# A change to a kernel

A Trainium2 kernel in Tile for eight cores. Each change is traced through the code before it is run; then its result is given, and at the end why.

## The inputs

From the reference program:

~~~python
D_MODEL = 1024
BATCH = 1
SEQ = 1024
DEPTH = 1
CHUNK = 64
BLOCK_Q = 128
SB_HEADS = 8
SB_HEAD_DIM = 64
SB_WIDTH = SB_HEADS * SB_HEAD_DIM
DIFF_HEADS = 4
DIFF_HEAD_DIM = 64
DIFF_WIDTH = DIFF_HEADS * 2 * DIFF_HEAD_DIM
REL_BUCKETS = 32
REL_MAX_DIST = 128
D_FF = 4 * D_MODEL
N_BRANCHES = 2
IN_COLS = 3 * SB_WIDTH + 3 * DIFF_WIDTH + N_BRANCHES * D_MODEL
NORM_EPS = 1e-6
kernel_name = "hybrid_stickbreak_diffattn_block"
_drawn_inputs = setup_float32
def setup_float32(seed: int = 0) -> dict:
    key = jax.random.key(0)
    ks = jax.random.split(key, 20)
    f32 = jnp.float32
    def w(k, shape, fan_in):
        return jax.random.normal(k, shape, f32) * (fan_in ** -0.5)
    def gain(k, shape):
        return 1.0 + 0.02 * jax.random.normal(k, shape, f32)
    return {
        "x": jax.random.normal(ks[0], (BATCH, SEQ, D_MODEL), f32),
        "w_in": w(ks[1], (DEPTH, D_MODEL, IN_COLS), D_MODEL),
        "w_sb_out": w(ks[2], (DEPTH, SB_WIDTH, D_MODEL), SB_WIDTH),
        "w_diff_out": w(ks[3], (DEPTH, DIFF_WIDTH, D_MODEL), DIFF_WIDTH),
        "w_o": w(ks[4], (DEPTH, D_MODEL, D_MODEL), D_MODEL),
        "lambda_q1": 0.1 * jax.random.normal(ks[5], (DEPTH, DIFF_HEAD_DIM), f32),
        "lambda_k1": 0.1 * jax.random.normal(ks[6], (DEPTH, DIFF_HEAD_DIM), f32),
        "lambda_q2": 0.1 * jax.random.normal(ks[7], (DEPTH, DIFF_HEAD_DIM), f32),
        "lambda_k2": 0.1 * jax.random.normal(ks[8], (DEPTH, DIFF_HEAD_DIM), f32),
        "w_subln": gain(ks[9], (DEPTH, 2 * DIFF_HEAD_DIM)),
        "rel_bias": 0.5 * jax.random.normal(ks[10], (REL_BUCKETS, DIFF_HEADS), f32),
        "g_pre_mix": gain(ks[11], (DEPTH, D_MODEL)),
        "g_post_mix": gain(ks[12], (DEPTH, D_MODEL)),
        "g_pre_mlp": gain(ks[13], (DEPTH, D_MODEL)),
        "g_post_mlp": gain(ks[14], (DEPTH, D_MODEL)),
        "w_up": w(ks[15], (DEPTH, D_MODEL, D_FF), D_MODEL),
        "w_down": w(ks[16], (DEPTH, D_FF, D_MODEL), D_FF),
    }
def setup_float32(seed=0):
    import zlib
    import numpy as np
    out = dict(_drawn_inputs(seed))
    spreads = {}
    factors = {'lambda_q1': 64.0,
     'w_subln': 4.401,
     'g_post_mix': 10.551,
     'g_pre_mlp': 12.679,
     'g_post_mlp': 18.233}
    for name, (base, spread) in spreads.items():
        noise = np.random.default_rng([zlib.crc32(name.encode()), seed]).standard_normal(out[name].shape)
        drawn = base * np.exp(spread * noise) if base else spread * noise
        out[name] = __import__('jax').numpy.asarray(drawn.astype(out[name].dtype))
    for name, factor in factors.items():
        out[name] = (out[name] * factor).astype(out[name].dtype)
    return out
def setup_inputs():
    return {k: jnp.asarray(v).astype(jnp.bfloat16) for k, v in setup_float32(0).items()}
~~~

## The kernel

This version passes the check below. Parts that the changes do not touch are left out, as marked.

~~~python
import contextlib
import concourse.bass as bass
import concourse.tile as tile
from concourse import mybir
from concourse.libnrt import PhysicalAddress
from concourse.replica_groups import get_dma_mask_from_physical, logical_to_physical_core_id
F32 = mybir.dt.float32
BF = mybir.dt.bfloat16
AF = mybir.ActivationFunctionType
OP = mybir.AluOpType
AX = mybir.AxisListType
POOL = mybir.EngineType.Pool
ALL = [list(range(8))]
EPS = 1e-6
STARTS = [0, 1, 2, 3, 4, 5, 6, 7, 8, 12, 16, 23, 32, 46, 64, 91]
def input_shard_spec():
    return {
        "x": (None, ("core_a", "core_b", "hbm"), None),
        "rel_bias": (None, ("core_a", "core_b")),
        "w_up": (None, None, "hbm"),
        "w_down": (None, "hbm", None),
    }
def route(arm, rank):
# ... lines 24 to 26 left out
    return dict(pid=pa.pnc, routing_id=pa.rid, dma_engine_mask=mask), bin(mask).count("1")
def kernel(tc, ins, outs):
    nc = tc.nc
    out = outs[0]
    x = ins["x"]
    w_in = ins["w_in"]
# ... lines 33 to 35 left out
    with st:
        cst = st.enter_context(tc.sbuf_pool(name="cst", bufs=1))
        sm = st.enter_context(tc.sbuf_pool(name="sm", bufs=2))
        early = contextlib.ExitStack()
        wk = early.enter_context(tc.sbuf_pool(name="wk", bufs=2))
        ps = st.enter_context(tc.psum_pool(name="ps", bufs=1))
        dram = st.enter_context(tc.tile_pool(name="dram", bufs=1, space=bass.MemoryType.DRAM))
        def bank(shape, dt, name):
            return ps.tile(shape, dt, name=name, tag="bank", bufs=7)
# ... lines 45 to 51 left out
        dve.memset(epsc[:], EPS)
        xown = cst.tile([128, 1024], BF, name="xown")
        nc.sync.dma_start(out=xown[:], in_=x[0, :, :])
        gcol = cst.tile([17, 128], BF, name="gcol")
        nc.sync.dma_start(out=gcol[0:8, :], in_=ins["g_pre_mix"][0, :].rearrange("(k p) -> k p", p=128))
        nc.sync.dma_start(out=gcol[8:16, :], in_=ins["g_pre_mlp"][0, :].rearrange("(k p) -> k p", p=128))
        nc.sync.dma_start(out=gcol[16:17, :], in_=ins["w_subln"][0:1, :])
        pid = nc.partition_id()
        wA = cst.tile([128, 8, 128], BF, name="wA")
        wB = cst.tile([128, 8, 128], BF, name="wB")
        wV = cst.tile([128, 8, 128], BF, name="wV")
        def wcols(off, n):
# ... lines 64 to 73 stand in the diff
        wo = cst.tile([128, 8, 1024], BF, name="wo")
        wup = cst.tile([128, 8, 2048], BF, name="wup")
        gpostB = cst.tile([128, 1024], BF, name="gpostB")
        gpmB = cst.tile([128, 1024], BF, name="gpmB")
        lams = []
        for n in ("lambda_q1", "lambda_k1", "lambda_q2", "lambda_k2"):
            lt = cst.tile([128, 64], BF, name="l_" + n)
            lams.append((lt, ins[n][0:1, :].to_broadcast([128, 64])))
        queue = []
        paced = []
        def sync_dep(a, b):
            tc.add_manual_dep(a.ins, b.ins.name, mybir.DependencyInfo(mybir.DependencyClass.Sync, mybir.DependencyReason.DATA), reason="pace")
        def pload(dst, src, first=None):
            d = nc.sync.dma_start(out=dst, in_=src)
            if first is not None:
                sync_dep(d, first)
            if paced:
                tc.add_manual_dep(d.ins, paced[-1].ins.name, mybir.DependencyInfo(mybir.DependencyClass.NoSync, mybir.DependencyReason.DATA), reason="order")
            if len(paced) >= 3:
                sync_dep(d, paced[-3])
            paced.append(d)
            return d
# ... lines 96 to 114 stand in the diff
        nones = cst.tile([128, 128], BF, name="nones")
        pool.memset(nones[:], -1.0)
# ... lines 117 to 123 stand in the diff
            wb = bank([128, 512], F32, "wb")
            for _ in range(n):
                pe.matmul(wb[:], lhsT=zb[:, 0:128], rhs=zb[:], start=True, stop=True)
        qTs = cst.tile([128, 1024], BF, name="qTs")
        qTd = cst.tile([128, 1024], BF, name="qTd")
        dve.memset(qTs[64:128, :], 0.0)
        dve.memset(qTd[0:64, :], 0.0)
        kT = cst.tile([128, 1024], BF, name="kT")
        V = cst.tile([128, 3, 8, 64], BF, name="V")
        lcum = cst.tile([128, 1024], BF, name="lcum")
        dve.memset(lcum[:], 0.0)
        yps = ps.tile([128, 8, 64], F32, name="yps", tag="acc", bufs=1)
        def rms_rstd(ss, scale, name, bias=None, w=1):
            r = sm.tile([128, w], F32, name=name)
            act.activation(r[:], ss, AF.Ln, scale=scale, bias=epsc[:] if bias is None else bias)
            act.activation(r[:], r[:], AF.Exp, scale=-0.5)
# ... lines 140 to 145 left out
        warm(5)
        junk = wk.tile([128, 1024], BF, name="P", bufs=3)
        act.activation(junk[:], xown[:], AF.Square, accum_out=ss[:])
        r = rms_rstd(ss[:], 1.0 / 1024, "rstd")
        pt = [bank([128, n, 128], BF, "pt") for n in (4, 4)]
        gps = bank([128, 32], BF, "gps")
        for k in range(8):
            pe.transpose(pt[k // 4][:, k % 4, :], xown[:, 128 * k:128 * k + 128], ident[:])
            if k == 2:
                pe.transpose(gps[:, 0:17], gcol[:], ident[0:17, 0:17])
        gT = cst.tile([128, 17], BF, name="gT")
        dve.tensor_copy(gT[:], gps[:, 0:17])
        gTf = cst.tile([128, 16], F32, name="gTf")
# ... lines 159 to 185 stand in the diff
            dve.tensor_copy(tabf[:], tab0[:])
            dve.tensor_scalar(tab[:], tabf[:], tabf[0:1, 15:16], None, OP.subtract)
            gvec = cst.tile([1, 384], BF, name="gvec")
            dve.memset(gvec[:], 0.0)
            for b in range(16):
                lo = STARTS[b]
                hi = STARTS[b + 1] - 1 if b < 15 else 255
                if b < 15:
                    dve.tensor_copy(gvec[0:1, 255 - hi:255 - lo + 1], tab[0:1, b:b + 1].to_broadcast([1, hi - lo + 1]))
# ... lines 195 to 200 stand in the diff
            gap = gd[:]
            nc.gpsimd.dma_start(out=brev[:], in_=bass.AP(gap.tensor, gap.offset, [[1, 128], [1, 256]]))
            pool.memset(brev[64:128, 192:256], -1.0e30)
# ... lines 204 to 210 stand in the diff
        PRI = {
            ('qk', 0): -0.28, ('v', 0): -0.12, ('g', 0): 1.15, ('qk', 1): -0.37, ('v', 1): -0.31, ('g', 1): 0.75,
            ('qk', 2): -0.69, ('v', 2): -0.04, ('g', 2): 1.19, ('qk', 3): -0.59, ('v', 3): 0.46, ('g', 3): 1.6,
            ('df', 0): 0.56, ('sb', 0, 0): 0.53, ('sb', 0, 1): 0.52, ('df', 1): 0.43, ('sb', 1, 0): 0.5, ('sb', 1, 1): 0.49,
            ('df', 2): 0.54, ('sb', 2, 0): 0.47, ('sb', 2, 1): 0.49, ('df', 3): 0.54, ('sb', 3, 0): -0.31, ('sb', 3, 1): 0.24,
            ('df', 4): 0.75, ('sb', 4, 0): 14.78, ('sb', 4, 1): -0.13, ('df', 5): 0.44, ('sb', 5, 0): 13.36, ('sb', 5, 1): -0.39,
            ('df', 6): 0.26, ('sb', 6, 0): 8.72, ('sb', 6, 1): -0.35, ('df', 7): 0.13, ('sb', 7, 0): 10.8, ('sb', 7, 1): -0.32,
            'lam': 1.22, 'so': 1.29, 'vx': 0.72, 'm': 12.58, 'lc': 0.43, ('dd', 7): 0,
            ('dd', 4): 0, ('pt', 3): 1, ('lcp', 3, 0): 1, 'rl': 0.7, ('dd', 0): 1, ('lcp', 3, 1): 1,
            ('dd', 1): 1, ('dd', 2): 1, ('pt', 0): 0, ('pt', 2): 1, ('pt', 1): 0, ('lcp', 2, 1): 0,
            ('dd', 3): 0, ('lcp', 5, 1): 0, ('pt', 4): 0, ('lcp', 1, 0): 1, ('lcp', 2, 0): 0, ('dd', 6): 0,
# ... lines 222 to 226 left out
        done = {}
        units = []
        last = {}
        def op(eng, cost, need=(), alloc=None, free=None, sets=(), lat=0.25):
            return dict(eng=eng, cost=cost, need=need, alloc=alloc or {}, free=free or {}, sets=sets, lat=lat)
        def add(name, gen, t=0.0):
            units.append([PRI.get(name, 0.0), gen, next(gen), t])
        def run_units():
            while units:
                best = None
                for u in units:
                    o = u[2]
                    if any(k not in done for k in o["need"]) or any(len(slots[r]) < n for r, n in o["alloc"].items()):
                        continue
                    t = max([u[3], FREE.get(o["eng"], 0.0)] + [done[k] for k in o["need"]])
                    for r, n in o["alloc"].items():
# ... lines 243 to 249 left out
                for r, n in o["alloc"].items():
# ... lines 251 to 256 left out
                for k in o["sets"]:
                    done[k] = end + o["lat"]
                try:
                    u[2] = next(u[1])
                    u[3] = end + (0.12 if u[2]["eng"] == o["eng"] else o["lat"])
                except StopIteration:
                    units.remove(u)
        PC = 0.0005
        def AC(n):
            return 0.07 + 0.00083 * n
        def DC(n):
# ... lines 268 to 281 stand in the diff
            def v2(tile_, lo):
                return tile_[lo:lo + 64, c0:c0 + 256].rearrange("p (t c) -> p t c", t=2)
            yield op("dve", DC(256), sets=[("q", 2 * p), ("q", 2 * p + 1)])
            dve.scalar_tensor_tensor(v2(qTs, 0), pq[0:64], 0.125, rs[0:64], OP.mult, OP.mult)
            yield op("dve", DC(256), sets=[("k", 2 * p), ("k", 2 * p + 1)])
            dve.tensor_tensor(kT[:, c0:c0 + 256].rearrange("p (t c) -> p t c", t=2), pk, rs, OP.mult)
# ... lines 288 to 312 stand in the diff
            if PRI.get(("lcp", j, c), 0) > 0:
                yield op("pool", 0.15 + 0.0019 * n, need=need, sets=[("lc", j, c)])
                pool.tensor_tensor(lcum[:, lo:hi], lcum[:, lo:hi], L[:, :n], OP.add)
            else:
                yield op("dve", 0.07 + 0.00055 * n, need=need, sets=[("lc", j, c)])
                dve.tensor_tensor(lcum[:, lo:hi], lcum[:, lo:hi], L[:, :n], OP.add)
        def u_stick(j, c):
            lo, hi = max(128 * j, 512 * c), 512 * c + 512
            n = hi - lo
            qn = [("q", t) for t in range(lo // 128, hi // 128)]
            diag = lo == 128 * j
            yield op("pe", (n + 128 * diag) * PC, need=[("k", j)] + qn, alloc={"bank": 1, "sb": 1})
            z = bank([128, 512], F32, "z")
            pe.matmul(z[:, :n], lhsT=kT[:, 128 * j:128 * j + 128], rhs=qTs[:, lo:hi], start=True, stop=True)
            if diag:
                pe.matmul(z[:, 0:128], lhsT=ident[:], rhs=nmask[:], start=False, stop=True, skip_group_check=True)
            yield op("act", AC(n))
            e = wk.tile([128, 512], F32, name="e", bufs=6)
            act.activation(e[:, :n], z[:, :n], AF.Exp)
            yield op("act", AC(n), sets=[("ln", j, c)])
            last["ln"] = act.activation(e[:, :n], e[:, :n], AF.Ln, bias=1.0)
            yield op("dve", DC(n))
            L = wk.tile([128, 512], BF, name="L", bufs=6)
            dve.scalar_tensor_tensor(L[:, :n], z[:, :n], 20.0, e[:, :n], OP.max, OP.min)
            yield op("pe", n * PC)
            pe.matmul(z[:, :n], lhsT=ntri[:], rhs=L[:, :n], start=False, stop=True, skip_group_check=True)
            if j < 4 * c + 3:
                yield op("pe", n * PC, need=[("lc", j + 1, c)], sets=[("o1", j, c)])
                pe.matmul(z[:, :n], lhsT=nones[:], rhs=lcum[:, lo:hi], start=False, stop=True, skip_group_check=True)
            else:
                done[("o1", j, c)] = 0.0
            if j > 0:
                add("lc", u_lcum(j, c, L, lo, hi), FREE["pe"])
            yield op("act", AC(n), free={"bank": 1})
            w = wk.tile([128, 512], BF, name="w", bufs=6)
            act.activation(w[:, :n], z[:, :n], AF.Exp)
            first = (j, c) == (7, 1)
            yield op("pe", n // 128 * 64 * PC, need=[("v", j)] + ([] if first else [("pv", 7, 1)]), sets=[("pv", j, c)], free={"sb": 1})
            for a in range(n // 128):
                t = lo // 128 + a
                pe.matmul(yps[:, t, :], lhsT=w[:, 128 * a:128 * a + 128], rhs=V[:, 0, j, :], start=first, stop=(j == 0), skip_group_check=True)
        dsend = cst.tile([128, 8, 128], BF, name="dsend")
        def u_diff(t):
# ... lines 356 to 359 left out
            for i, (a, b) in enumerate(cks):
                yield op("pe", (b - a + 128) * PC, need=[("qd", t), ("bias",)] + [("k", j) for j in range(a // 128, b // 128)] + ([("s", t + 1)] if t < 7 else []), alloc={"bank": 1, "df": 1} if i == 0 else {"bank": 1}, sets=[("s", t)] if i == nc_ - 1 else [])
                s_ = bank([128, 512], F32, "s_")
                ss_.append(s_)
                pe.matmul(s_[:, :b - a], lhsT=qTd[:, 128 * t:128 * t + 128], rhs=kT[:, a:b], start=True, stop=True)
                for o in range(2):
                    kt = t - 1 + o
                    if a <= 128 * kt < b:
                        pe.matmul(s_[:, 128 * kt - a:128 * kt - a + 128], lhsT=jrev[:], rhs=brev[:, 128 * o:128 * o + 128], start=False, stop=True, skip_group_check=True)
            nm = sm.tile([128, 2], F32, name="nm", bufs=4)
            for i, (a, b) in enumerate(cks):
# ... lines 371 to 375 left out
            P = wk.tile([128, 1024], BF, name="P", bufs=3)
            l = sm.tile([128, 2], F32, name="l", bufs=4)
            rl = sm.tile([128, 1], F32, name="rl", bufs=4)
            for i, (a, b) in enumerate(cks):
                yield op("act", AC(b - a) + 0.1, free={"bank": 1})
                act.activation(P[:, a:b], ss_[i][:, :b - a], AF.Exp, bias=nm[:, 0:1], accum_out=l[:, i:i + 1])
            add("rl", u_recip(t, l, rl, nc_), FREE["act"] + 0.2)
            yield op("pe", nk * PC, alloc={"bank": 1})
# ... lines 384 to 387 left out
            PT = wk.tile([128, 8, 128], BF, name="PT", bufs=3)
            if PRI.get(("pt", t), 0) > 0:
                yield op("act", AC(nk), free={"bank": 1})
                act.activation(PT[:, 0:t + 1, :], tp[:, 0:t + 1, :], AF.Copy)
# ... lines 392 to 394 left out
            yield op("pe", nk * PC, need=[("vd",)], alloc={"bank": 1})
# ... lines 396 to 398 left out
            if PRI.get(("dd", t), 0) > 0:
                yield op("act", 0.2, need=[("rl", t)], free={"bank": 1, "df": 1}, sets=[("d", t)])
                act.activation(dsend[:, t, :], o_[:], AF.Copy, scale=rl[:])
            else:
                yield op("dve", 0.22, need=[("rl", t)], free={"bank": 1, "df": 1}, sets=[("d", t)])
                dve.tensor_scalar(dsend[:, t, :], o_[:], rl[:], None, OP.mult)
        def u_recip(t, l, rl, nc_):
            yield op("dve", 0.14 if nc_ == 2 else 0.07, sets=[("rl", t)])
            if nc_ == 2:
                dve.tensor_tensor(l[:, 0:1], l[:, 0:1], l[:, 1:2], OP.add)
            dve.reciprocal(rl[:], l[:, 0:1])
# ... lines 410 to 416 stand in the diff
                for k in range(8):
                    pe.matmul(pg[:, m, :], lhsT=wG[:, k, c:c + 128], rhs=hown[:, k, :], start=(k == 0), stop=(k == 7))
            eg = wk.tile([128, 512], F32, name="e", bufs=6)[:].rearrange("p (m c) -> p m c", m=4)
            yield op("act", AC(512), free={"bank": 1})
            act.activation(eg, pg[:], AF.Exp, scale=-1.0)
            yield op("act", AC(512))
            act.activation(eg, eg, AF.Ln, bias=1.0)
            yield op("act", AC(512), sets=[("g", g)])
            act.activation(sg[:, 4 * g:4 * g + 4, :], eg, AF.Exp, scale=-1.0)
        ysend = cst.tile([128, 8, 64], BF, name="ysend")
# ... lines 427 to 440 stand in the diff
            for a in range(4):
                tpyi = pe.transpose(tpy[:, a, :], yr[:, a, :], ident[:])
            arrived(tpyi)
            yield op("dve", 0.34, free={"bank": 1})
            dve.tensor_copy(yT[:], tpy[:])
            for hh in range(2):
                yield op("pe", 2048 * PC, need=[("g", hh)], alloc={"bank": 1})
                psb = bank([128, 4, 128], F32, "psb")
                for nt in range(4):
                    for k in range(4):
                        c = 128 * (4 * hh + nt)
                        pe.matmul(psb[:, nt, :], lhsT=wsb[:, k, c:c + 128], rhs=yT[:, k, :], start=(k == 0), stop=(k == 3))
                yield op("dve", DC(512), free={"bank": 1}, sets=[("t1", hh)])
                sl = slice(4 * hh, 4 * hh + 4)
# ... lines 455 to 468 stand in the diff
                yield op("dve", 0.42, need=[("lam",)])
                ydi = dve.scalar_tensor_tensor(yd[:, :, 64 * o:64 * o + 64], dr[:, :, 1, 64 - 64 * o:128 - 64 * o], neglam[:], dr[:, :, 0, 64 * o:64 * o + 64], OP.mult, OP.add)
            arrived(ydi)
            ydq = wk.tile([128, 512], F32, name="e", bufs=6)[:].rearrange("p (h c) -> p h c", h=4)
            dss = wk.tile([128, 4], F32, name="dss", bufs=1)
            yield op("dve", 0.7, sets=[("dss",)])
            dve.tensor_tensor(ydq[:, 2:4, :], yd[:, 2:4, :], yd[:, 2:4, :], OP.mult)
            dve.tensor_reduce(dss[:, 2:4], ydq[:, 2:4, :], AX.X, OP.add)
            yield op("act", 0.9)
            for h in range(2):
                act.activation(ydq[:, h, :], yd[:, h, :], AF.Square, accum_out=dss[:, h:h + 1])
            drs = rms_rstd(dss[:], 1.0 / 128, "drs", w=4)
            ydn = wk.tile([128, 4, 128], BF, name="ydn", bufs=1)
            yield op("dve", 0.48, sets=[("ydn",)])
            dve.tensor_tensor(ydn[:, 1:4, :], yd[:, 1:4, :], drs[:, 1:4].unsqueeze(2).to_broadcast([128, 3, 128]), OP.mult)
            yield op("act", 0.2)
            act.activation(ydn[:, 0, :], yd[:, 0, :], AF.Copy, scale=drs[:, 0:1])
            ydT = wk.tile([128, 4, 128], BF, name="ydT", bufs=1)
            tpd = []
            for h in range(2):
                yield op("pe", 0.13, alloc={"bank": 1})
                tpd.append(bank([128, 2, 128], BF, "tpd"))
# ... lines 491 to 493 left out
            act.activation(ydT[:, 0:2, :], tpd[0][:], AF.Copy, scale=subw[:])
            yield op("dve", 0.3, free={"bank": 1})
            dve.tensor_scalar(ydT[:, 2:4, :], tpd[1][:], subw[:], None, OP.mult)
            for q_ in range(4):
                yield op("pe", 1024 * PC, alloc={"bank": 1})
                pdf = bank([128, 2, 128], F32, "pdf")
                for nn in range(2):
                    nt = 2 * q_ + nn
                    for k in range(4):
                        pe.matmul(pdf[:, nn, :], lhsT=wdf[:, k, 128 * nt:128 * nt + 128], rhs=ydT[:, k, :], start=(k == 0), stop=(k == 3))
                add("m", u_merge(q_, pdf), FREE["pe"] + 0.2)
        def u_merge(q_, pdf):
            sl = slice(2 * q_, 2 * q_ + 2)
            yield op("dve", 0.34, need=[("g", 2 + q_ // 2)], free={"bank": 1})
            dve.tensor_tensor(mT[:, sl, :], sg[:, 8 + 2 * q_:10 + 2 * q_, :], pdf[:], OP.mult)
            yield op("dve", 0.21, need=[("t1", q_ // 2)])
            dve.tensor_tensor(mT[:, sl, :], mT[:, sl, :], t1[:, sl, :], OP.add)
        def u_lam():
            lsum = wk.tile([128, 2], F32, name="lsum", bufs=1)
            lj = wk.tile([128, 64], F32, name="lj", bufs=1)
            for i in range(2):
                yield op("dve", 0.3, need=[("lamw",)])
                dve.tensor_tensor(lj[:], lams[2 * i][0][:], lams[2 * i + 1][0][:], OP.mult)
                dve.tensor_reduce(lsum[:, i:i + 1], lj[:], AX.X, OP.add)
            lexp = wk.tile([128, 2], F32, name="lexp", bufs=1)
            yield op("act", 0.1)
            act.activation(lexp[:], lsum[:], AF.Exp)
            yield op("dve", 0.2, sets=[("lam",)])
            dve.tensor_tensor(neglam[:], lexp[:, 1:2], lexp[:, 0:1], OP.subtract)
            dve.tensor_scalar(neglam[:], neglam[:], 0.2, None, OP.subtract)
        wdn = cst.tile([128, 16, 1024], BF, name="wdn", tag="wG")
        held = []
        def arrived(inst):
            held.append(inst)
# ... lines 528 to 549 stand in the diff
            add(("qk", p), u_qk(p))
            add(("v", p), u_v(p))
        for j, c in sticks:
            add(("sb", j, c), u_stick(j, c))
        for i, t in enumerate(range(7, -1, -1)):
# ... lines 555 to 561 stand in the diff
        run_units()
        early.close()
        late = st.enter_context(tc.sbuf_pool(name="late", bufs=1, reuse_waits="tile"))
        pieces = ((0, 512), (512, 768), (768, 1024))
        po = [bank([128, b - a], F32, "po") for a, b in pieces]
        for i, ks in ((0, range(4)), (1, range(4)), (2, range(4)), (0, range(4, 8)), (1, range(4, 8)), (2, range(4, 8))):
            a, b = pieces[i]
            for k in ks:
                pe.matmul(po[i][:], lhsT=mT[:, k, :], rhs=wo[:, k, a:b], start=(k == 0), stop=(k == 7))
        ss1 = late.tile([128, 3], F32, name="ss1")
        junk1 = late.tile([128, 1024], BF, name="junk1")
        pg1 = late.tile([128, 1024], BF, name="pg1")
        b1 = late.tile([128, 1], F32, name="b1")
        for i, (a, b) in enumerate(pieces):
            act.activation(junk1[:, a:b], po[i][:], AF.Square, accum_out=ss1[:, i:i + 1])
        def gpost(i):
            a, b = pieces[i]
            dve.tensor_tensor(pg1[:, a:b], po[i][:], gpostB[:, a:b], OP.mult)
        gpost(0)
        dve.tensor_tensor(b1[:], ss1[:, 0:1], ss1[:, 1:2], OP.add)
        dve.tensor_scalar(b1[:], b1[:], 1.0 / 1024, EPS, OP.mult, OP.add)
        gpost(1)
        gpost(2)
        r1 = rms_rstd(ss1[:, 2:3], 1.0 / 1024, "r1", bias=b1[:])
        dr1 = late.tile([128, 128], BF, name="dr1")
        dve.tensor_scalar(dr1[:], ident[:], r1[:], None, OP.mult)
# ... lines 588 to 590 left out
        for (a, b), tp_ in zip(cuts, tpx):
            for k in range(a, b):
                pe.matmul(tp_[:, k - a, :], lhsT=xown[:, 128 * k:128 * k + 128], rhs=ident[:], start=(k == a), stop=False, skip_group_check=True)
# ... lines 594 to 596 left out
        for (a, b), tp_ in zip(cuts, tpx):
            for k in range(a, b):
                pe.matmul(tp_[:, k - a, :], lhsT=pg1[:, 128 * k:128 * k + 128], rhs=dr1[:], start=False, stop=True, skip_group_check=True)
            if a == 0:
                for k in range(a, b):
                    act.activation(x2T[:, k, :], tp_[:, k - a, :], AF.Copy, scale=gTf[:, 8 + k:9 + k])
            else:
                dve.tensor_tensor(x2T[:, a:b, :], tp_[:], gT[:, 8 + a:8 + b].unsqueeze(2).to_broadcast([128, b - a, 128]), OP.mult)
        order.close()
        x2 = late.tile([128, 1024], BF, name="x2")
        for c in range(2):
            sl = slice(512 * c, 512 * c + 512)
            dve.scalar_tensor_tensor(x2[:, sl], pg1[:, sl], r1[:], xown[:, sl], OP.mult, OP.add)
        def collect(dst, src, n, stream):
            with tc.collective(replica_groups=ALL, shared_outs=[dst[:, 1:8]], sems=1, stream=stream) as cc:
                (sem,) = cc.sems
                for arm in tc.SwitchCoreId([POOL], n=128):
                    r = int(arm.logical) % 8
                    if r:
                        to, _ = route(arm, 0)
                        cc.remote_dma(dst[:, r], src, remote_sem=sem, **to)
                    else:
                        cc.wait_entry_barrier(synchronizes=[dst[:, 1:8]])
                        cc.wait_inc(sem, arrivals(arm, 1, 8), acquire=[dst[:, 1:8]])
        def arrivals(arm, lo, hi):
            me = arm.pa.phys
            return sum(bin(get_dma_mask_from_physical(logical_to_physical_core_id(int(arm.logical) + q), me)).count("1") for q in range(lo, hi))
        W = 512
        xall = cst.tile([128, 8, W], BF, name="xall", tag="wsb")
        mall = cst.tile([128, 8, W], BF, name="mall", tag="wdf")
        xpT = late.tile([128, 8, 128], BF, name="xpT")
        with tc.collective(replica_groups=ALL, shared_outs=[xpT[:]], sems=1, stream="x") as cc:
            (sem,) = cc.sems
            for arm in tc.SwitchCoreId([POOL], n=128):
                to, n = route(arm, (int(arm.logical) % 8) ^ 1)
                cc.remote_dma(xpT[:], x2T[:], remote_sem=sem, **to)
            cc.wait_inc(sem, 16, acquire=[xpT[:]])
# ... lines 634 to 638 left out
        dve.tensor_tensor(r2s[:], r2[:], r2[:], OP.mult)
        r24 = late.tile([128, 1], F32, name="r24")
        dve.tensor_scalar(r24[:], r2s[:], r2s[:], 1.0 / 1024, OP.mult, OP.mult)
        uT = late.tile([128, 2, 16, 128], BF, name="uT")
        def up(slot, src):
            for g in range(4):
                pu = bank([128, 4, 128], F32, "pu")
                for m in range(4):
                    c = 128 * (4 * g + m)
                    for k in range(8):
                        pe.matmul(pu[:, m, :], lhsT=wup[:, k, c:c + 128], rhs=src[:, k, :], start=(k == 0), stop=(k == 7))
                rl_ = late.tile([128, 4, 128], BF, name="rl_", bufs=2)
                act.activation(rl_[:], pu[:], AF.Relu)
                dve.tensor_tensor(uT[:, slot, 4 * g:4 * g + 4, :], rl_[:], rl_[:], OP.mult)
# ... lines 653 to 662 left out
        for c in range(2):
            sl = slice(512 * c, 512 * c + 512)
            act.activation(part[:, sl], pdp[c][:], AF.Copy)
        prv = late.tile([128, 1024], BF, name="prv")
        with tc.collective(replica_groups=ALL, shared_outs=[prv[:]], sems=1, stream="p") as cc:
            (sem,) = cc.sems
            for arm in tc.SwitchCoreId([POOL], n=128):
                to, n = route(arm, (int(arm.logical) % 8) ^ 1)
                cc.remote_dma(prv[:], part[:], remote_sem=sem, **to)
            cc.wait_inc(sem, 16, acquire=[prv[:]])
# ... lines 673 to 676 left out
        for i, (a, b) in enumerate(((0, 512), (512, 896), (896, 1024))):
# ... lines 678 to 682 left out
                    pe.matmul(pdo[:, :n], lhsT=ident[:], rhs=prv[:, a:b], start=False, stop=False)
            act.activation(junk1[:, a:b], pdo[:, :n], AF.Square, accum_out=ss3[:, i:i + 1])
            dve.scalar_tensor_tensor(mgA[:] if i == 0 else mgB[:, a - W:b - W], pdo[:, :n], r2s[:], gpmB[:, a:b], OP.mult, OP.mult)
            if i == 0:
                collect(mall, mgA[:], 8, "m")
            if i == 1:
                dve.tensor_tensor(b3[:], ss3[:, 0:1], ss3[:, 1:2], OP.add)
                dve.tensor_scalar(b3[:], b3[:], r24[:], EPS, OP.mult, OP.add)
        r3 = rms_rstd(ss3[:, 2:3], r24[:], "r3", bias=b3[:])
        fcuts = ((512, 768), (768, 1024))
        groups = (((1, 4), (4, 8)), ((1, 8),))
        fin = late.tile([128, 1024], BF, name="fin")
# ... lines 695 to 703 stand in the diff
                r = int(arm.logical) % 8
                if r:
                    to, _ = route(arm, 0)
# ... lines 707 to 713 stand in the diff
                    for i, (c, lo, hi) in enumerate(parts):
                        cc.wait_inc(sems[i], arrivals(arm, lo, hi), acquire=[bufs[i]])
        with tc.If(pid == 0):
            def rows(lo, hi, a, b):
                return out[0, 128 * lo:128 * hi, a:b].rearrange("(r p) f -> p r f", p=128)
            def store(eng, buf, lo, hi, a, b):
                if hi - lo > 1:
                    eng.dma_start(out=rows(lo, hi, a, b), in_=buf)
                else:
                    eng.dma_start(out=out[0, 128 * lo:128 * hi, a:b], in_=buf)
            def finish(eng, r):
                eng.scalar_tensor_tensor(mall[:, r], mall[:, r], r3all[:, r], xall[:, r], OP.mult, OP.add)
            def store_b(eng, i):
                c, lo, hi = parts[i]
                store(eng, bufs[i], lo, hi, *fcuts[c])
            sp, aq = nc.sync, nc.scalar
            with tc.manual_schedule(engines={mybir.EngineType.SP, ACTe, DVEe}):
                store(sp, fin[:, 512:768], 0, 1, 512, 768)
                store(aq, fin[:, 768:1024], 0, 1, 768, 1024)
                dve.scalar_tensor_tensor(fin[:, 0:W], mgA[:], r3[:], x2[:, 0:W], OP.mult, OP.add)
                for r in (1, 2):
                    finish(dve, r)
                for r in (5, 6, 7):
                    act.activation(mall[:, r], mall[:, r], AF.Copy, scale=r3all[:, r])
# ... lines 738 to 740 left out
                store(sp, fin[:, 0:W], 0, 1, 0, W)
# ... lines 742 to 750 left out
~~~

## The check

Each version is built for the chip and then run in the instruction-level simulator with its race detector on. The run must end, and the outputs must be finite and agree with the reference within bounds. A version can fail by a data race, a semaphore race, a deadlock, NaN or inf, wrong values, a read of memory that it has not written, or a refusal by the build. The simulator fills memory that was never written with NaN and refuses most reads of bytes that still belong to an earlier tile. Tile gives a tile its slot at its first write; tiles of one tag take their slots in the order in which the code first writes them, while other ready work may be reordered; a deadlock over slots is found when the kernel is built.

## Change 1, to the kernel above

~~~diff
--- before.py
+++ after.py
@@ -64,10 +64,8 @@
             return w_in[0, :, bass.ds(off, n)].rearrange("(k p) n -> p k n", p=128)
         nc.sync.dma_start(out=wA[:, :, 0:64], in_=wcols(pid * 64, 64))
         nc.sync.dma_start(out=wA[:, :, 64:128], in_=wcols(pid * 64 + 1536, 64))
-        nc.sync.dma_start(out=wB[:, :, 0:64], in_=wcols(pid * 64 + 512, 64))
-        nc.sync.dma_start(out=wB[:, :, 64:128], in_=wcols(pid * 64 + 2048, 64))
         tab0 = cst.tile([1, 32], BF, name="tab0")
-        nc.sync.dma_start(out=tab0[:], in_=ins["rel_bias"][:, 0:1].rearrange("b o -> o b"))
+        nc.gpsimd.dma_start(out=tab0[:], in_=ins["rel_bias"][:, 0:1].rearrange("b o -> o b"))
         wsb = cst.tile([128, 4, 1024], BF, name="wsb", tag="wsb")
         wG = cst.tile([128, 8, 2048], BF, name="wG", tag="wG")
         wdf = cst.tile([128, 4, 1024], BF, name="wdf", tag="wdf")
@@ -96,19 +94,18 @@
         def load_rest(first):
             pload(wV[:, :, 0:64], wcols(pid * 64 + 1024, 64), first)
             pload(wV[:, :, 64:128], wcols(pid * 64 + 2560, 64))
-            for k in range(8):
-                pload(wG[:, k, :], w_in[0, 128 * k:128 * k + 128, 3072:5120])
-            for k in range(2):
-                pload(wsb[:, 2 * k:2 * k + 2, :], ins["w_sb_out"][0, 256 * k:256 * k + 256, :].rearrange("(k p) n -> p k n", p=128))
+            for g in range(4):
+                for k in range(4):
+                    pload(wG[:, 2 * k:2 * k + 2, 512 * g:512 * g + 512], w_in[0, 256 * k:256 * k + 256, 3072 + 512 * g:3584 + 512 * g].rearrange("(k p) n -> p k n", p=128))
+            for k in range(4):
+                pload(wsb[:, k, :], ins["w_sb_out"][0, 128 * k:128 * k + 128, :])
             for lt, src in lams:
                 pload(lt[:], src)
-            for k in range(2):
-                pload(wdf[:, 2 * k:2 * k + 2, :], ins["w_diff_out"][0, 256 * k:256 * k + 256, :].rearrange("(k p) n -> p k n", p=128))
             for k in range(4):
-                pload(wo[:, 2 * k:2 * k + 2, :], ins["w_o"][0, 256 * k:256 * k + 256, :].rearrange("(k p) n -> p k n", p=128))
+                pload(wdf[:, k, :], ins["w_diff_out"][0, 128 * k:128 * k + 128, :])
+            for k in range(8):
+                pload(wo[:, k, :], ins["w_o"][0, 128 * k:128 * k + 128, :])
             pload(gpostB[:], ins["g_post_mix"][0:1, :].to_broadcast([128, 1024]))
-            for k in range(2):
-                pload(wup[:, k, :], ins["w_up"][0, 128 * k:128 * k + 128, :])
         ntri = cst.tile([128, 128], BF, name="ntri")
         pool.memset(ntri[:], -1.0)
         pool.affine_select(ntri[:], ntri[:], pattern=[[-1, 128]], compare_op=OP.is_ge, fill=0.0, base=0, channel_multiplier=1)
@@ -117,7 +114,7 @@
         nmask = cst.tile([128, 128], BF, name="nmask")
         pool.memset(nmask[:], 0.0)
         pool.affine_select(nmask[:], nmask[:], pattern=[[1, 128]], compare_op=OP.is_gt, fill=-1.0e30, base=0, channel_multiplier=-1)
-        hTs = [cst.tile([128, 8, 4, 128], BF, name="hT%d" % i, tag="hT%d" % i) for i in range(2)]
+        hTs = [cst.tile([128, 8, 2, 128], BF, name="hT%d" % i, tag="hT%d" % i) for i in range(4)]
         zb = cst.tile([128, 512], BF, name="zb")
         dve.memset(zb[:], 0.0)
         def warm(n):
@@ -159,27 +156,34 @@
         dve.tensor_copy(gTf[:], gps[:, 0:16])
         subw = cst.tile([128, 1], F32, name="subw")
         xg = cst.tile([128, 8, 128], BF, name="xg")
-        dve.tensor_tensor(xg[:, 0:4, :], pt[0][:], gT[:, 0:4].unsqueeze(2).to_broadcast([128, 4, 128]), OP.mult)
+        for i in range(2):
+            dve.tensor_tensor(xg[:, 2 * i:2 * i + 2, :], pt[0][:, 2 * i:2 * i + 2, :], gT[:, 2 * i:2 * i + 2].unsqueeze(2).to_broadcast([128, 2, 128]), OP.mult)
         for k in range(4, 8):
-            act.activation(xg[:, k, :], pt[1][:, k - 4, :], AF.Copy, scale=gTf[:, k:k + 1])
+            xgi = act.activation(xg[:, k, :], pt[1][:, k - 4, :], AF.Copy, scale=gTf[:, k:k + 1])
+            if k == 4:
+                for o in range(2):
+                    d = nc.sync.dma_start(out=wB[:, :, 64 * o:64 * o + 64], in_=wcols(pid * 64 + 512 + 1536 * o, 64))
+                    sync_dep(d, xgi)
         rall = cst.tile([128, 8, 132], F32, name="rall")
         pay = cst.tile([128, 132], F32, name="pay")
         dve.memset(pay[:, 128:132], 0.0)
         hown = cst.tile([128, 8, 128], BF, name="hown")
-        with tc.collective(replica_groups=ALL, shared_outs=[hTs[0][:], hTs[1][:], rall[:]], sems=3, stream="h") as cc:
+        with tc.collective(replica_groups=ALL, shared_outs=[h[:] for h in hTs] + [rall[:]], sems=5, stream="h") as cc:
             incs = []
-            for i in range(2):
-                incs.append(cc.remote_dma_broadcast_einops(hTs[i][:].rearrange("p r k c -> p r (k c)"), xg[:, 4 * i:4 * i + 4, :].rearrange("p k c -> p (k c)"), remote_sem=cc.sems[i], repeat="R p f -> S p R f"))
-            sem2 = cc.sems[2]
+            def send(i):
+                incs.append(cc.remote_dma_broadcast_einops(hTs[i][:].rearrange("p r k c -> p r (k c)"), xg[:, 2 * i:2 * i + 2, :].rearrange("p k c -> p (k c)"), remote_sem=cc.sems[i], repeat="R p f -> S p R f"))
+            for i in range(3):
+                send(i)
+            sem2 = cc.sems[4]
             dg = cst.tile([128, 128], F32, name="dg")
             dve.tensor_scalar(dg[:], identf[:], r[:], None, OP.mult)
             prs = bank([128, 128], F32, "prs")
             pe.matmul(prs[:], lhsT=onesf[:], rhs=dg[:], start=True, stop=True)
-            warm(14)
+            warm(9)
             dve.tensor_copy(pay[:, 0:128], prs[:])
             dve.tensor_copy(pay[:, 128:129], r[:])
             inc2 = cc.remote_dma_broadcast_einops(rall[:], pay[:], remote_sem=sem2, repeat="R p f -> S p R f")
-            dve.tensor_tensor(hown[:], xg[:], pay[:, 0:128].unsqueeze(1).to_broadcast([128, 8, 128]), OP.mult)
+            send(3)
             dve.tensor_scalar(subw[:], gT[:, 16:17], 0.8, None, OP.mult)
             tab = cst.tile([1, 32], F32, name="tab")
             tabf = cst.tile([1, 32], F32, name="tabf")
@@ -195,6 +199,7 @@
                 lo2, hi2 = max(lo, 1), min(hi, 63)
                 if hi2 >= lo2:
                     dve.tensor_copy(gvec[0:1, 255 + lo2:255 + hi2 + 1], tab[0:1, 16 + b:17 + b].to_broadcast([1, hi2 - lo2 + 1]))
+            dve.tensor_tensor(hown[:], xg[:], pay[:, 0:128].unsqueeze(1).to_broadcast([128, 8, 128]), OP.mult)
             gd = dram.tile([1, 384], BF, name="gd")
             nc.gpsimd.dma_start(out=gd[:], in_=gvec[:])
             brev = cst.tile([128, 256], BF, name="brev")
@@ -204,7 +209,7 @@
             jrev = cst.tile([128, 128], BF, name="jrev")
             pool.memset(jrev[:], 1.0)
             pool.affine_select(jrev[:], jrev[:], pattern=[[1, 128]], compare_op=OP.is_equal, fill=0.0, base=-127, channel_multiplier=1)
-            for i in range(2):
+            for i in range(4):
                 cc.wait_inc(cc.sems[i], incs[i], acquire=[hTs[i][:]])
             cc.wait_inc(sem2, inc2, acquire=[rall[:]])
         last = {}
@@ -268,14 +273,15 @@
             return 0.08 + 0.00104 * n
         def u_qk(p):
             c0 = 256 * p
-            for i in range(4):
-                half = i // 2
-                yield op("pe", 1024 * PC, alloc={"bank": 1} if i == 0 else None, need=[("h", half)])
+            for i in range(8):
+                qr, wt, cc0 = i // 2, (wA, wB)[i % 2], 256 * (i % 2)
+                yield op("pe", 512 * PC, alloc={"bank": 1} if i == 0 else None, need=[("h", qr)] + ([("wB",)] if i == 1 else []), sets=[("pe2",)] if (i, p) == (4, 3) else [])
                 if i == 0:
                     pab = bank([128, 512], F32, "pab")
-                wt, cc0 = (wB, 256) if i % 2 else (wA, 0)
-                for k in range(4):
-                    last.setdefault("pe", pe.matmul(pab[:, cc0:cc0 + 256], lhsT=wt[:, 4 * half + k, :], rhs=hTs[half][:, 2 * p:2 * p + 2, k, :], start=(i == 0 and k == 0), stop=(half == 1 and k == 3), skip_group_check=True))
+                for k in range(2):
+                    mm = pe.matmul(pab[:, cc0:cc0 + 256], lhsT=wt[:, 2 * qr + k, :], rhs=hTs[qr][:, 2 * p:2 * p + 2, k, :], start=(i == 0 and k == 0), stop=(qr == 3 and k == 1), skip_group_check=True)
+                if (i, p) == (4, 3):
+                    last["pe"] = mm
             pq = pab[:, 0:256].rearrange("p (t c) -> p t c", t=2)
             pk = pab[:, 256:512].rearrange("p (t c) -> p t c", t=2)
             rs = rall[:, 2 * p:2 * p + 2, 0:128]
@@ -288,25 +294,26 @@
             yield op("dve", DC(256), sets=[("qd", 2 * p), ("qd", 2 * p + 1)], free={"bank": 1})
             dve.scalar_tensor_tensor(v2(qTd, 64), pq[64:128], 0.125, rs[64:128], OP.mult, OP.mult)
         def u_v(p):
-            for i in range(4):
-                half, u = i // 2, i % 2
-                yield op("pe", 512 * PC, alloc={"bank": 1} if i == 0 else None, need=[("wV",), ("h", half)])
+            for i in range(8):
+                qr, u = i // 2, i % 2
+                yield op("pe", 256 * PC, alloc={"bank": 1} if i == 0 else None, need=[("wV",), ("ldd",), ("h", qr)])
                 if i == 0:
                     pv = bank([128, 2, 128], F32, "pv")
-                for k in range(4):
-                    pe.matmul(pv[:, u, :], lhsT=hTs[half][:, 2 * p + u, k, :], rhs=wV[:, 4 * half + k, :], start=(i == 0 and k == 0), stop=(half == 1 and k == 3), skip_group_check=True)
+                for k in range(2):
+                    pe.matmul(pv[:, u, :], lhsT=hTs[qr][:, 2 * p + u, k, :], rhs=wV[:, 2 * qr + k, :], start=(i == 0 and k == 0), stop=(qr == 3 and k == 1), skip_group_check=True)
             for u in range(2):
                 t = 2 * p + u
                 yield op("act", AC(128), sets=[("v", t)], free={"bank": 1} if u else None)
                 act.activation(V[:, 0:2, t, :], pv[:, u, :].rearrange("p (a d) -> p a d", a=2), AF.Copy, scale=rall[:, t, 128:129])
         def u_vx():
-            yield op("pool", 4.0, need=[("v", t) for t in range(8)], sets=[("vd",)])
+            yield op("none", 3.2, need=[("v", t) for t in range(8)], sets=[("vd",)])
             with tc.collective(replica_groups=ALL, shared_outs=[V[:, 2]], sems=1, stream="v") as cc:
                 (sem,) = cc.sems
                 for arm in tc.SwitchCoreId([POOL], n=128):
                     to, n = route(arm, (int(arm.logical) % 8) ^ 1)
                     cc.remote_dma(V[:, 2], V[:, 1], remote_sem=sem, **to)
                 cc.wait_inc(sem, 16, acquire=[V[:, 2]])
+            exchange()
         def u_lcum(j, c, L, lo, hi):
             n = hi - lo
             need = [("o1", j, c)] + ([("lc", j + 1, c)] if j < 4 * c + 3 else [])
@@ -410,7 +417,7 @@
         sg = cst.tile([128, 16, 128], BF, name="sg")
         def u_gate(g):
             for m in range(4):
-                yield op("pe", 1024 * PC, need=[("wG",)], alloc={"bank": 1} if m == 0 else None)
+                yield op("pe", 1024 * PC, need=[("wG", g)], alloc={"bank": 1} if m == 0 else None)
                 if m == 0:
                     pg = bank([128, 4, 128], F32, "pg")
                 c = 128 * (4 * g + m)
@@ -427,14 +434,26 @@
         yrecv = cst.tile([128, 8, 64], BF, name="yrecv")
         yT = cst.tile([128, 4, 128], BF, name="yT")
         t1 = cst.tile([128, 8, 128], BF, name="t1")
+        drecv = cst.tile([128, 8, 128], BF, name="drecv")
+        xch = {}
+        def exchange():
+            if not xch:
+                xch["cm"] = tc.collective(replica_groups=ALL, shared_outs=[yrecv[:], drecv[:]], sems=2, stream="a")
+                xch["cc"] = xch["cm"].__enter__()
+                xch["n"] = 0
+            return xch["cc"]
+        def exchanged():
+            xch["n"] += 1
+            if xch["n"] == 2:
+                xch["cm"].__exit__(None, None, None)
         def u_sbout():
             yield op("dve", DC(512), need=[("pv", 0, 0), ("pv", 0, 1)])
             dve.tensor_copy(ysend[:], yps[:])
-            with tc.collective(replica_groups=ALL, shared_outs=[yrecv[:]], sems=1, stream="a") as cc:
-                (sem,) = cc.sems
-                inc = cc.remote_dma_broadcast_einops(yrecv[:], ysend[:], remote_sem=sem, rearrange="R p S f -> S p R f")
-                cc.wait_inc(sem, inc, acquire=[yrecv[:]])
-            yield op("pool", 4.0)
+            cc = exchange()
+            inc = cc.remote_dma_broadcast_einops(yrecv[:], ysend[:], remote_sem=cc.sems[0], rearrange="R p S f -> S p R f")
+            cc.wait_inc(cc.sems[0], inc, acquire=[yrecv[:]])
+            exchanged()
+            yield op("none", 3.0)
             yield op("pe", 512 * PC, alloc={"bank": 1})
             tpy = bank([128, 4, 128], BF, "tpy")
             yr = yrecv[:].rearrange("p (a b) f -> p a (b f)", b=2)
@@ -455,14 +474,13 @@
                 dve.tensor_tensor(t1[:, sl, :], sg[:, sl, :], psb[:], OP.mult)
         neglam = cst.tile([128, 1], F32, name="neglam")
         mT = cst.tile([128, 8, 128], BF, name="mT")
-        drecv = cst.tile([128, 8, 128], BF, name="drecv")
         def u_dx():
             yield op("none", 0.0, need=[("d", t) for t in range(8)])
-            with tc.collective(replica_groups=ALL, shared_outs=[drecv[:]], sems=1, stream="a") as cc:
-                (sem,) = cc.sems
-                inc = cc.remote_dma_broadcast_einops(drecv[:], dsend[:], remote_sem=sem, rearrange="R p S f -> S p R f")
-                cc.wait_inc(sem, inc, acquire=[drecv[:]])
-            yield op("pool", 2.4)
+            cc = exchange()
+            inc = cc.remote_dma_broadcast_einops(drecv[:], dsend[:], remote_sem=cc.sems[1], rearrange="R p S f -> S p R f")
+            cc.wait_inc(cc.sems[1], inc, acquire=[drecv[:]])
+            exchanged()
+            yield op("none", 2.4)
             dr = drecv[:].rearrange("p (h b) f -> p h b f", b=2)
             yd = wk.tile([128, 512], F32, name="e", bufs=6)[:].rearrange("p (h c) -> p h c", h=4)
             for o in range(2):
@@ -528,22 +546,25 @@
             if len(held) == 2:
                 load_down()
         def load_down():
-            for k in range(2, 8):
-                d = pload(wup[:, k, :], ins["w_up"][0, 128 * k:128 * k + 128, :], held[0] if k == 2 else None)
-                if k == 2:
-                    sync_dep(d, held[1])
+            for g in range(4):
+                for k in range(2):
+                    d = pload(wup[:, 4 * k:4 * k + 4, 512 * g:512 * g + 512], ins["w_up"][0, 512 * k:512 * k + 512, 512 * g:512 * g + 512].rearrange("(k p) n -> p k n", p=128), held[0] if g + k == 0 else None)
+                    if g + k == 0:
+                        sync_dep(d, held[1])
             pload(gpmB[:], ins["g_post_mlp"][0:1, :].to_broadcast([128, 1024]))
             for k in range(8):
                 pload(wdn[:, 2 * k:2 * k + 2, :], ins["w_down"][0, 256 * k:256 * k + 256, :].rearrange("(k p) n -> p k n", p=128))
         def u_load():
-            yield op("none", 0.0, need=[("q", 7)])
+            yield op("none", 0.0, need=[("pe2",)], sets=[("ldd",)])
             load_rest(last["pe"])
         sticks = [(7, 1), (6, 1), (5, 1), (4, 1), (3, 1), (3, 0), (2, 1), (2, 0), (1, 1), (1, 0), (0, 1), (0, 0)]
-        done[("h", 0)] = 0.0
-        done[("h", 1)] = 3.0
-        done[("bias",)] = 8.0
-        done[("wG",)] = 20.0
-        done[("wV",)] = 6.5
+        for i, t in enumerate((0.0, 2.9, 4.4, 7.3)):
+            done["h", i] = t
+        done[("wB",)] = 1.1
+        done[("bias",)] = 11.0
+        for g in range(4):
+            done["wG", g] = 14.0 + 4.0 * g
+        done[("wV",)] = 8.4
         add("vx", u_vx())
         add("ld", u_load())
         for i, p in enumerate((3, 2, 1, 0)):
@@ -555,7 +576,7 @@
             add(("df", t), u_diff(t))
         add("so", u_sbout())
         add("dx", u_dx())
-        done[("lamw",)] = 35.0
+        done[("lamw",)] = 35.5
         add("lam", u_lam())
         for g in range(4):
             add(("g", g), u_gate(g))
@@ -695,9 +716,9 @@
         for a, b in fcuts:
             dve.scalar_tensor_tensor(fin[:, a:b], mgB[:, a - W:b - W], r3[:], x2[:, a:b], OP.mult, OP.add)
         r3all = late.tile([128, 8, 1], F32, name="r3all")
-        fall = cst.tile([128, 2, 8, 256], BF, name="fall", tag="hT0")
+        fall = [cst.tile([128, 8, 256], BF, name="fall%d" % c, tag="hT%d" % c) for c in range(2)]
         parts = [(c, lo, hi) for c in range(2) for lo, hi in groups[c]]
-        bufs = [fall[:, c, lo:hi] for c, lo, hi in parts]
+        bufs = [fall[c][:, lo:hi] for c, lo, hi in parts]
         with tc.collective(replica_groups=ALL, shared_outs=bufs + [r3all[:, 1:8]], sems=len(parts) + 1, stream="g") as cc:
             sems = cc.sems
             for arm in tc.SwitchCoreId([POOL], n=128):
@@ -707,7 +728,7 @@
                     cc.remote_dma(r3all[:, r], r3[:], remote_sem=sems[-1], **to)
                     for i, (c, lo, hi) in enumerate(parts):
                         if lo <= r < hi:
-                            cc.remote_dma(fall[:, c, r], fin[:, fcuts[c][0]:fcuts[c][1]], remote_sem=sems[i], **to)
+                            cc.remote_dma(fall[c][:, r], fin[:, fcuts[c][0]:fcuts[c][1]], remote_sem=sems[i], **to)
                 else:
                     cc.wait_entry_barrier(synchronizes=bufs + [r3all[:, 1:8]])
                     cc.wait_inc(sems[-1], arrivals(arm, 1, 8), acquire=[r3all[:, 1:8]])
~~~

### Trace

1. The diff, in order.
- Early loads: wB leaves the first SP loads; `tab0` moves to the Pool queue.
- `load_rest`: wG in 16 blocks, wsb, wdf and wo in single 128-row blocks, no wup.
- `hTs`: four tiles [128,8,2,128], tags hT0 to hT3.
- xg: two half-size DVE products; the wB loads now wait on `xgi`.
- Collective "h": 5 semaphores, 4 broadcasts; `hown` is computed later.
- `u_qk`, `u_v`: 8 steps of two k-blocks.
- `u_vx`: `exchange()` at its end. `u_gate`: key ("wG", g).
- `u_sbout`, `u_dx`: one collective "a" with two semaphores, entered and exited by hand.
- `load_down`: all of wup. `u_load`: needs ("pe2",). Start times change.
- `fall`: two tiles, tags hT0 and hT1.

2. Early loads. Is wB written before its first read? The DMAs to `wB[:, :, 64 * o:64 * o + 64]` use offsets 512 and 512 + 1536 = 2048, the removed ones. They are emitted at k == 4, long before `run_units()`, so Tile orders the matmuls behind them. `sync_dep(d, xgi)` makes SP wait for an ACT instruction. That instruction needs pt[1] and gTf, hence xown and gcol, which SP loaded earlier. No cycle. `sync_dep` is defined above this use. `tab0` stays a plain DRAM-to-SBUF copy without a dtype change, so the Pool queue may issue it.

3. `load_rest`. First block g=0,k=0: columns 0:512, rows 0:256, source columns 3072:3584. Middle g=2,k=1: tile columns 1024:1536, k-slots 2:4, source columns 4096:4608, rows 256:512. Last g=3,k=3: columns 1536:2048, k-slots 6:8, source columns 4608:5120, rows 768:1024. All 8×2048 elements are covered. wsb and wdf take k 0..3 (512 rows), wo takes k 0..7 (1024 rows). Those sources have exactly that many rows.

4. `load_down`. wup: k=0 writes slots 0:4 from rows 0:512, k=1 writes 4:8 from rows 512:1024, for g 0..3 over 2048 columns. The last dimension of w_up is sharded by "hbm", so 2048 columns per side agree with the tile. `held[0]` and `held[1]` are attached only at g+k==0; later loads follow by the `paced` links. `up` is traced after `run_units()`, where both `arrived` calls have run, so no part of wup is read unwritten.

5. Can wdn's wait for wG's slot close a cycle? wdn takes the slot when the gate matmuls are finished with wG. Those matmuls need wG loads earlier on SP and `hown`, neither of which stands behind wdn on SP. This closes.

6. xg and the broadcasts. DVE writes xg 0:2 from pt[0] 0:2 with gT 0:2, then 2:4 with gT 2:4; ACT writes 4..7. `send(i)` reads xg[:, 2i:2i+2], giving [128,256], and the destination view is [128,8,256]. The xg writes are emitted before the sends. `incs` grows as 0,1,2 and then 3, so `incs[i]` belongs to `cc.sems[i]`; the statistics use `cc.sems[4]`. Could one wait be met by another's increments? All five semaphores are distinct, so no.

7. `hown` now follows the gvec copies on DVE. Its sources xg and pay[:,0:128] are not rewritten, and the only reader is `u_gate`, emitted later. Closed.

8. `u_qk` by hand. i=0: qr 0, wA, columns 0:256, k-blocks 0 and 1, start only at k=0. i=1: wB, columns 256:512, start False. The Trainium skill (PSUM) states that the first flag clears bits over the whole bank on the quadrants written and that a clear bit means overwrite. The second half is therefore overwritten first, then accumulated. i=4: qr 2, wA, blocks 4 and 5. i=7: qr 3, wB, blocks 6 and 7, stop at the last. Every column range gets 8 k-blocks. Could a wB matmul get ahead of the clearing one? It is issued later on PE, and the TensorE page states that MATMULs start and complete in program order. wB's DMA also starts later than wA's.

9. `u_v` by hand. i=0: u=0, start; i=1: u=1 at clear bits; i=7: qr 3, u=1, blocks 6 and 7. The weight index 2*qr+k reaches 7. Correct for both u.

10. Keys. `done["h", i]` is the tuple ("h", i), the key requested. Can `last["pe"]` be missing when `load_rest(last["pe"])` runs? `run_units` sets `done` for the chosen op and at once executes `next(u[1])`, which stores `mm` at (4,3). `u_load` is chosen only in a later round. `("ldd",)` works likewise: `load_rest` runs in the same round, before any `u_v` step, so wV is written before it is read. Does a gate get emitted before wG's load? Its key exists from the start at 14 + 4g, while qk p=3 i=4 needs time 4.4. The exact choice rule is in left-out lines, but the gates carry late times and positive priorities.

11. The DMA behind `last["pe"]`: wV waits for qk p=3 step 4, which needs wA, wB and hTs[0..2]. None is behind wV on SP, so there is no cycle.

12. The joined collective. After the "v" block ends, `exchange()` enters "a" with yrecv and drecv; both are cst tiles with no earlier contents. `u_sbout` sends on `cc.sems[0]` and waits on it; `u_dx` uses `cc.sems[1]`. `exchanged()` exits at n == 2, so both waits precede the exit. Separate semaphores mean that y's arrivals cannot satisfy d's wait. Is it closed before "x" opens? `run_units` exhausts every unit, so yes.

13. Could `u_sbout` or `u_dx` precede `u_vx` and nest "v" in "a"? `u_dx` needs all ("d", t), which come after `need=[("vd",)]`, set by `u_vx`. `u_sbout` needs ("pv",0,0) and ("pv",0,1), the end of the lcum chain, while `u_vx` needs only the v keys at priority 0.72. The nesting is unlikely.

14. Does an open collective forbid other work? Collective "h" already holds DVE, PE and Pool instructions inside its body, and plain DMAs too. Is a Pool wait able to hang? Each core issues its broadcast before its own wait, and the core code is the same, so the orders agree. A Pool lcum behind the wait is delayed, not needed by an earlier send. Reads of yrecv before the exit follow the `wait_inc` that acquires it. What the exit emits is not printed.

15. Slots. The order over tags "e", "w", "P" and the seven banks follows the new model times. `alloc` still meters banks, sb and df, but the yd, ydq and gate "e" tiles are not metered, and the replayed order cannot be formed without the left-out lines. Changing "pool" to "none" alters only predicted times. This is a residual risk, with no cycle visible.

16. `fall`. Each is 8×256 bf16 = 4096 bytes; each hT tile is 8×2×128 bf16 = 4096 bytes. Slots match and the total stays the same. hT0 and hT1 readers are the qk and v matmuls, finished long before "g". `bufs` keeps shapes [128,3,256], [128,4,256] and [128,7,256]; `fall[c][:, r]` lands within them for r in 1..7. Row 0 is never stored from `fall` in the printed lines.

17. Weighing. Indices, accumulation flags, semaphore counts and first writes all close. The riskiest new access is the remote write to drecv under the early-entered collective, closed by `cc.wait_inc(cc.sems[1], inc, acquire=[drecv[:]])` ahead of `dr`'s reads. What remains is a possible slot deadlock from the changed emission order, with nothing printed that shows one. The forecast is a pass.

Verdict before the run: it passes the check (chance of passing: 82 in 100).

### Result

The version passed the check.

## Why change 1 passed

A near version read memory that it had not written, or went out of bounds:

~~~text
concourse.bass_interp.WorkerFailure: Worker process crashed during simulation: 1 (exit code 1), 3 (exit code 1), 4 (exit code 1), 7 (exit code 1)
Worker 1 raised RuntimeError: Attempt to read data for sbuf tensor wV_132 (id: 14) accessed memory that's uninitialized
(The other workers' errors are in this exception's `raised`, and on stderr.)
~~~

From that version to this one:

~~~diff
--- before.py
+++ after.py
@@ -276,9 +276,11 @@
             for i in range(8):
                 qr, wt, cc0 = i // 2, (wA, wB)[i % 2], 256 * (i % 2)
-                yield op("pe", 512 * PC, alloc={"bank": 1} if i == 0 else None, need=[("h", qr)] + ([("wB",)] if i == 1 else []))
+                yield op("pe", 512 * PC, alloc={"bank": 1} if i == 0 else None, need=[("h", qr)] + ([("wB",)] if i == 1 else []), sets=[("pe2",)] if (i, p) == (4, 3) else [])
                 if i == 0:
                     pab = bank([128, 512], F32, "pab")
                 for k in range(2):
-                    last.setdefault("pe", pe.matmul(pab[:, cc0:cc0 + 256], lhsT=wt[:, 2 * qr + k, :], rhs=hTs[qr][:, 2 * p:2 * p + 2, k, :], start=(i == 0 and k == 0), stop=(qr == 3 and k == 1), skip_group_check=True))
+                    mm = pe.matmul(pab[:, cc0:cc0 + 256], lhsT=wt[:, 2 * qr + k, :], rhs=hTs[qr][:, 2 * p:2 * p + 2, k, :], start=(i == 0 and k == 0), stop=(qr == 3 and k == 1), skip_group_check=True)
+                if (i, p) == (4, 3):
+                    last["pe"] = mm
             pq = pab[:, 0:256].rearrange("p (t c) -> p t c", t=2)
             pk = pab[:, 256:512].rearrange("p (t c) -> p t c", t=2)
@@ -295,5 +297,5 @@
             for i in range(8):
                 qr, u = i // 2, i % 2
-                yield op("pe", 256 * PC, alloc={"bank": 1} if i == 0 else None, need=[("wV",), ("h", qr)])
+                yield op("pe", 256 * PC, alloc={"bank": 1} if i == 0 else None, need=[("wV",), ("ldd",), ("h", qr)])
                 if i == 0:
                     pv = bank([128, 2, 128], F32, "pv")
@@ -554,5 +556,5 @@
                 pload(wdn[:, 2 * k:2 * k + 2, :], ins["w_down"][0, 256 * k:256 * k + 256, :].rearrange("(k p) n -> p k n", p=128))
         def u_load():
-            yield op("none", 0.0, need=[("q", 7)])
+            yield op("none", 0.0, need=[("pe2",)], sets=[("ldd",)])
             load_rest(last["pe"])
         sticks = [(7, 1), (6, 1), (5, 1), (4, 1), (3, 1), (3, 0), (2, 1), (2, 0), (1, 1), (1, 0), (0, 1), (0, 0)]
~~~

The easiest place to break was wV. `load_rest`, which writes wV, is emitted by `u_load` among the units that `run_units` replays, while ("wV",) is only a preset model time, 8.4. It says nothing about whether the load has been emitted. If a `u_v` step is emitted first, its matmul reads a tile with no earlier write.

The near version had that gap: `u_load` needed ("q", 7) and `u_v` only ("wV",) and ("h", qr). Its run ended with "sbuf tensor wV_132 ... accessed memory that's uninitialized".

Here `need=[("wV",), ("ldd",), ("h", qr)]` holds every `u_v` step until `sets=[("ldd",)]`, and `load_rest` runs in the turn in which that op is chosen. ("pe2",) is set by step 4 of p = 3, whose matmul is stored as `last["pe"]` in that same turn, so the load is emitted earlier than under ("q", 7) and has its anchor. The rule, from the code: a unit runs only when all its `need` keys are in `done`.

The kernel before the change had no such key either. There emission order alone protected wV, with presets 3.0 for the last hT half and 6.5 for wV. The new 7.3 and 8.4 leave less room, the likely reason the near version crossed.

On a chip. No chip run of this version is shown, and a pass in the simulator leaves that open.

The trace in hindsight. The forecast was right; step 10 decided it, through ("ldd",).

Step 14 is false: "A Pool lcum behind the wait is delayed". `cc.wait_inc` by default executes nothing and holds no engine, so no Pool instruction waits there; accesses to the acquired buffers do. The hang it argued away could not arise that way.

Step 10 for the gates ("late times and positive priorities"), step 13 ("unlikely") and step 15 rested on left-out selection lines or a guess. The pass settles them for this order. Step 10 also missed `u_lam`, which needs only ("lamw",), preset at 35.5, though `load_rest` writes its inputs; there too only emission order protects the read. Step 1 miscounts collective "h": with the statistics' `inc2` it has five broadcasts, not 4.

To carry over. When a software-ordered kernel emits a load from one unit and its readers from others, check that each reader needs a key set by the loading unit, because a preset time does not ensure that the write is emitted first.
